# Start-up order of the input projection: a run of TensorE matmuls before the first transposes, and the x transposes moved into the first column group's k loop

A Trainium2 kernel in Tile, reviewed for correctness before it was run.

## The reference

~~~python
import math
import jax, jax.numpy as jnp
from jax import lax
import numpy as np
D_MODEL = 2048
BATCH = 1
SEQ = 256
DEPTH = 1
DN_HEAD_DIM = 128
DN_HEADS = (D_MODEL // 2) // DN_HEAD_DIM
DN_WIDTH = DN_HEADS * DN_HEAD_DIM
CONV_WIDTH = 4
CHUNK = 64
POOL_WINDOWS = (2, 4, 8, 16)
POOL_GROUPS = len(POOL_WINDOWS)
POOL_WIDTH = D_MODEL - DN_WIDTH
POOL_GROUP_DIM = POOL_WIDTH // POOL_GROUPS
MIX_WIDTH = DN_WIDTH + POOL_WIDTH
IN_COLS = 4 * DN_WIDTH + 2 * DN_HEADS + POOL_WIDTH
N_EXPERTS = 16
N_GROUPS = 4
EXPERTS_PER_GROUP = N_EXPERTS // N_GROUPS
TOP_K = 2
D_EXPERT = 1024
DISPATCH_BLOCK = 128
PLE_DIM = 256
ALPHA = (2.0 * DEPTH) ** 0.25
BETA_INIT = (8.0 * DEPTH) ** -0.25
LN_EPS = 1e-5
RMS_EPS = 1e-6
kernel_name = "hybrid_deltanet_pool_groupmoe_deepnorm"
def layer_norm(x, g, b):
    xf = x.astype(jnp.float32)
    mu = jnp.mean(xf, -1, keepdims=True)
    var = jnp.mean(jnp.square(xf - mu), -1, keepdims=True)
    y = (xf - mu) * lax.rsqrt(var + LN_EPS) * g.astype(jnp.float32) + b.astype(jnp.float32)
    return y.astype(x.dtype)
def l2norm(t):
    return t * lax.rsqrt(jnp.sum(t * t, -1, keepdims=True) + RMS_EPS)
def causal_conv_silu(x, w):
    S = x.shape[1]
    xp = jnp.pad(x, ((0, 0), (CONV_WIDTH - 1, 0), (0, 0)))
    y = xp[:, 0:S] * w[0]
    for j in range(1, CONV_WIDTH):
        y = y + xp[:, j:j + S] * w[j]
    return jax.nn.silu(y)
def chunk_gated_delta_rule(q, k, v, beta, g):
    B, S, H, Dk = q.shape
    Dv = v.shape[-1]
    N = S // CHUNK
    def to_chunks(t):
        t = jnp.moveaxis(t, 2, 1)
        return t.reshape((B, H, N, CHUNK) + t.shape[3:])
    q = to_chunks(l2norm(q) * (Dk ** -0.5))
    k = to_chunks(l2norm(k))
    v = to_chunks(v)
    beta = to_chunks(beta)
    g = to_chunks(g)
    gam = jnp.cumsum(g, -1)
    ci = jnp.arange(CHUNK)
    incl = ci[:, None] >= ci[None, :]
    strict = ci[:, None] > ci[None, :]
    decay = jnp.exp(jnp.where(incl, gam[..., :, None] - gam[..., None, :], -jnp.inf))
    kb = k * beta[..., None]
    a = jnp.where(strict, jnp.einsum('bhnid,bhnjd->bhnij', kb, k) * decay, 0.0)
    lhs = a + jnp.eye(CHUNK, dtype=a.dtype)
    rhs = jnp.concatenate([v * beta[..., None], kb * jnp.exp(gam)[..., None]], -1)
    sol = lax.linalg.triangular_solve(lhs, rhs, left_side=True, lower=True, unit_diagonal=True)
    u, w = sol[..., :Dv], sol[..., Dv:]
    attn_qk = jnp.einsum('bhnid,bhnjd->bhnij', q, k) * decay
    q_dec = q * jnp.exp(gam)[..., None]
    k_dec = k * jnp.exp(gam[..., -1:] - gam)[..., None]
    chunk_decay = jnp.exp(gam[..., -1])
    def step(state, inp):
        qd, kd, wc, uc, aqk, cd = inp
        v_new = uc - jnp.einsum('bhck,bhkv->bhcv', wc, state)
        o = jnp.einsum('bhck,bhkv->bhcv', qd, state) + jnp.einsum('bhij,bhjv->bhiv', aqk, v_new)
        state = state * cd[..., None, None] + jnp.einsum('bhck,bhcv->bhkv', kd, v_new)
        return state, o
    xs = (jnp.moveaxis(q_dec, 2, 0), jnp.moveaxis(k_dec, 2, 0), jnp.moveaxis(w, 2, 0),
          jnp.moveaxis(u, 2, 0), jnp.moveaxis(attn_qk, 2, 0), jnp.moveaxis(chunk_decay, 2, 0))
    state0 = jnp.zeros((B, H, Dk, Dv), jnp.float32)
    _, o = lax.scan(step, state0, xs)
    o = jnp.moveaxis(o, 0, 2).reshape(B, H, S, Dv)
    return jnp.moveaxis(o, 1, 2)
def gated_deltanet_group(qkv_raw, z, b_raw, a_raw, conv_w, a_log, dt_bias, norm_w):
    B, S, _ = qkv_raw.shape
    qkv = causal_conv_silu(qkv_raw, conv_w).astype(jnp.float32)
    q, k, v = jnp.split(qkv, 3, axis=-1)
    q = q.reshape(B, S, DN_HEADS, DN_HEAD_DIM)
    k = k.reshape(B, S, DN_HEADS, DN_HEAD_DIM)
    v = v.reshape(B, S, DN_HEADS, DN_HEAD_DIM)
    beta = jax.nn.sigmoid(b_raw.astype(jnp.float32))
    g = -jnp.exp(a_log.astype(jnp.float32)) * jax.nn.softplus(a_raw.astype(jnp.float32) + dt_bias.astype(jnp.float32))
    o = chunk_gated_delta_rule(q, k, v, beta, g)
    o = o * lax.rsqrt(jnp.mean(o * o, -1, keepdims=True) + RMS_EPS) * norm_w.astype(jnp.float32)
    o = o * jax.nn.silu(z.astype(jnp.float32).reshape(B, S, DN_HEADS, DN_HEAD_DIM))
    return o.reshape(B, S, DN_WIDTH).astype(qkv_raw.dtype)
def multiscale_pool_group(u, w_pool, scale):
    B, S, _ = u.shape
    ug = u.astype(jnp.float32).reshape(B, S, POOL_GROUPS, POOL_GROUP_DIM)
    cs = jnp.cumsum(ug, axis=1)
    t = jnp.arange(S)
    outs = []
    for gi, win in enumerate(POOL_WINDOWS):
        csg = cs[:, :, gi]
        shifted = jnp.pad(csg[:, :S - win], ((0, 0), (win, 0), (0, 0)))
        cnt = jnp.minimum(t + 1, win).astype(jnp.float32)
        outs.append((csg - shifted) / cnt[None, :, None] - ug[:, :, gi])
    d = jnp.stack(outs, axis=2)
    y = jnp.einsum('bsgc,gcd->bsgd', d, w_pool.astype(jnp.float32))
    return (y.reshape(B, S, POOL_WIDTH) * scale.astype(jnp.float32)).astype(u.dtype)
def grouped_top2_moe(h, w_router, b_router, w_gate, w_up, w_down):
    T, D = h.shape
    TK = T * TOP_K
    logits = h.astype(jnp.float32) @ w_router.astype(jnp.float32) + b_router.astype(jnp.float32)
    probs = jax.nn.softmax(logits, -1).reshape(T, N_GROUPS, EXPERTS_PER_GROUP)
    group_score = jnp.sum(lax.top_k(probs, TOP_K)[0], -1)
    g_sel = jnp.argmax(group_score, -1)
    in_group = jnp.take_along_axis(probs, g_sel[:, None, None], axis=1)[:, 0]
    top_p, top_i = lax.top_k(in_group, TOP_K)
    expert_idx = g_sel[:, None] * EXPERTS_PER_GROUP + top_i
    gate = top_p / jnp.sum(top_p, -1, keepdims=True)
    flat_e = expert_idx.reshape(-1).astype(jnp.int32)
    flat_tok = jnp.repeat(jnp.arange(T, dtype=jnp.int32), TOP_K)
    flat_w = gate.reshape(-1)
    order = jnp.argsort(flat_e)
    se = flat_e[order]
    counts = jnp.bincount(flat_e, length=N_EXPERTS).astype(jnp.int32)
    start = jnp.cumsum(counts) - counts
    pcounts = (counts + DISPATCH_BLOCK - 1) // DISPATCH_BLOCK * DISPATCH_BLOCK
    pend = jnp.cumsum(pcounts)
    pstart = pend - pcounts
    dest = pstart[se] + jnp.arange(TK, dtype=jnp.int32) - start[se]
    n_rows = TK + N_EXPERTS * DISPATCH_BLOCK
    n_blocks = n_rows // DISPATCH_BLOCK
    src_tok = jnp.full((n_rows,), T, jnp.int32).at[dest].set(flat_tok[order])
    src_w = jnp.zeros((n_rows,), jnp.float32).at[dest].set(flat_w[order])
    block_start = jnp.arange(n_blocks, dtype=jnp.int32) * DISPATCH_BLOCK
    block_e = jnp.minimum(jnp.searchsorted(pend, block_start, side='right'), N_EXPERTS - 1)
    h_pad = jnp.concatenate([h, jnp.zeros((1, D), h.dtype)], 0)
    x_rows = h_pad[src_tok].reshape(n_blocks, DISPATCH_BLOCK, D)
    def expert_rows(args):
        xb, e = args
        hid = jax.nn.silu(xb @ w_gate[e]) * (xb @ w_up[e])
        return hid @ w_down[e]
    y_rows = lax.map(expert_rows, (x_rows, block_e)).reshape(n_rows, D)
    y_rows = y_rows * src_w[:, None].astype(y_rows.dtype)
    out = jax.ops.segment_sum(y_rows, src_tok, num_segments=T + 1)
    return out[:T]
def setup_inputs(seed: int = 0) -> dict:
    key = jax.random.key(seed)
    ks = jax.random.split(key, 24)
    f32 = jnp.float32
    nrm = lambda k, shape: jax.random.normal(k, shape, f32)
    dt = jnp.exp(jax.random.uniform(ks[5], (DEPTH, DN_HEADS), f32, math.log(1e-3), math.log(1e-1)))
    return {
        "x": nrm(ks[0], (BATCH, SEQ, D_MODEL)),
        "p": nrm(ks[1], (DEPTH, BATCH, SEQ, PLE_DIM)),
        "w_in": nrm(ks[2], (DEPTH, D_MODEL, IN_COLS)) * D_MODEL ** -0.5,
        "conv_w": nrm(ks[3], (DEPTH, CONV_WIDTH, 3 * DN_WIDTH)) * CONV_WIDTH ** -0.5,
        "a_log": jnp.log(jax.random.uniform(ks[4], (DEPTH, DN_HEADS), f32, 1.0, 16.0)),
        "dt_bias": dt + jnp.log(-jnp.expm1(-dt)),
        "dn_norm_w": 1.0 + 0.02 * nrm(ks[6], (DEPTH, DN_HEAD_DIM)),
        "pool_w": nrm(ks[7], (DEPTH, POOL_GROUPS, POOL_GROUP_DIM, POOL_GROUP_DIM)) * POOL_GROUP_DIM ** -0.5,
        "pool_scale": 1.0 + 0.1 * nrm(ks[8], (DEPTH, POOL_WIDTH)),
        "w_out": nrm(ks[9], (DEPTH, MIX_WIDTH, D_MODEL)) * (MIX_WIDTH ** -0.5 * BETA_INIT),
        "ln1_g": 1.0 + 0.02 * nrm(ks[10], (DEPTH, D_MODEL)),
        "ln1_b": 0.02 * nrm(ks[11], (DEPTH, D_MODEL)),
        "w_router": nrm(ks[12], (D_MODEL, N_EXPERTS)) * D_MODEL ** -0.5,
        "b_router": 0.01 * nrm(ks[13], (N_EXPERTS,)),
        "w_e_gate": nrm(ks[14], (DEPTH, N_EXPERTS, D_MODEL, D_EXPERT)) * D_MODEL ** -0.5,
        "w_e_up": nrm(ks[15], (DEPTH, N_EXPERTS, D_MODEL, D_EXPERT)) * D_MODEL ** -0.5,
        "w_e_down": nrm(ks[16], (DEPTH, N_EXPERTS, D_EXPERT, D_MODEL)) * (D_EXPERT ** -0.5 * BETA_INIT),
        "ln2_g": 1.0 + 0.02 * nrm(ks[17], (DEPTH, D_MODEL)),
        "ln2_b": 0.02 * nrm(ks[18], (DEPTH, D_MODEL)),
        "w_ple_proj": nrm(ks[19], (DEPTH, PLE_DIM, D_MODEL)) * (PLE_DIM ** -0.5 * BETA_INIT),
        "w_ple_gate": nrm(ks[20], (DEPTH, D_MODEL, D_MODEL)) * D_MODEL ** -0.5,
    }
def reference(x, p, w_in, conv_w, a_log, dt_bias, dn_norm_w, pool_w, pool_scale, w_out,
              ln1_g, ln1_b, w_router, b_router, w_e_gate, w_e_up, w_e_down, ln2_g, ln2_b,
              w_ple_proj, w_ple_gate):
    B, S, D = x.shape
    splits = [3 * DN_WIDTH, 4 * DN_WIDTH, 4 * DN_WIDTH + DN_HEADS, 4 * DN_WIDTH + 2 * DN_HEADS]
    for i in range(DEPTH):
        proj = x @ w_in[i]
        qkv_raw, z, b_raw, a_raw, u = jnp.split(proj, splits, axis=-1)
        y_dn = gated_deltanet_group(qkv_raw, z, b_raw, a_raw, conv_w[i], a_log[i], dt_bias[i], dn_norm_w[i])
        y_pool = multiscale_pool_group(u, pool_w[i], pool_scale[i])
        mix = jnp.concatenate([y_dn, y_pool], -1) @ w_out[i]
        x = layer_norm(ALPHA * x + mix, ln1_g[i], ln1_b[i])
        ffn = grouped_top2_moe(x.reshape(B * S, D), w_router, b_router,
                               w_e_gate[i], w_e_up[i], w_e_down[i]).reshape(B, S, D)
        x = layer_norm(ALPHA * x + ffn, ln2_g[i], ln2_b[i])
        x = x + jax.nn.sigmoid(x @ w_ple_gate[i]) * (p[i] @ w_ple_proj[i])
    return x
_drawn_inputs = setup_inputs
def setup_inputs(seed=0):
    import zlib
    import numpy as np
    out = dict(_drawn_inputs(seed))
    spreads = {}
    factors = {'dn_norm_w': 3.555, 'ln2_g': 2.948, 'ln2_b': 2.963}
    for name, (base, spread) in spreads.items():
        noise = np.random.default_rng([zlib.crc32(name.encode()), seed]).standard_normal(out[name].shape)
        drawn = base * np.exp(spread * noise) if base else spread * noise
        out[name] = __import__('jax').numpy.asarray(drawn.astype(out[name].dtype))
    for name, factor in factors.items():
        out[name] = (out[name] * factor).astype(out[name].dtype)
    return out
~~~

## The kernel before

This version passed the check below.

Parts that the change does not touch are left out, as marked.

~~~python
import math
from collections import deque
from itertools import chain
from contextlib import ExitStack
import concourse.bass as bass
import concourse.tile as tile
from concourse import mybir
from concourse.bass import ds
F32 = mybir.dt.float32
F32R = mybir.dt.float32r
I32 = mybir.dt.int32
AF = mybir.ActivationFunctionType
ALU = mybir.AluOpType
AX = mybir.AxisListType
PSUM = bass.MemoryType.PSUM
D = 2048
S = 256
NB = S // 128
NE = 16
DE = 1024
PLE = 256
SL = 64
FAR = 4096.0
KC = D // 128
LOOK = 3
LOOKP = 2
B0, B1 = 5, 1
RING, HTS, HLN, OVER = 5, 3, 6, 4
SW, ADDV = 6, (7,)
GATES, KEEP, GSP, GHP, CR, CE, CY, GY = (9, 13, 15, 18), (22, 24, 26, 28), (8, 30), (11, 60), 24, 26, 2, 0
G0, G1 = 14, 15
DA, DS, DU, DT, DV, DW, DR, DN = (6, 8), (12, 10), (3, 3), (4, 4), (6, 2), (3, 3), (4, 4), (14, 8)
DH = 128
NH = 8
CONV = 4
ALPHA = 2.0 ** 0.25
LN_EPS = 1e-5
RMS_EPS = 1e-6
def trunk(tc, x, p, w_in, conv_w, a_log, dt_bias, dn_norm_w, pool_w, pool_scale, w_out,
# ... lines 40 to 43 left out
    with es:
        es.enter_context(tc.manual_schedule())
        const = es.enter_context(tc.tile_pool(name="const", bufs=1, side="left"))
        rawH = es.enter_context(tc.tile_pool(name="rawH", bufs=4, side="left"))
        head = ExitStack()
        es.push(head)
        hconst = head.enter_context(tc.tile_pool(name="hconst", bufs=1, side="left"))
        ident = const.tile([128, 128], F32, name="ident")
        gt, onesr = (hconst.tile([128, 128], F32R, name=n) for n in ("gt", "onesr"))
        shift = hconst.tile([128, 128], F32, name="shift")
        le = hconst.tile([128, 128], F32, name="le")
        ones = hconst.tile([128, 128], F32, name="ones")
        pair = hconst.tile([128, 128], F32, name="pair")
        nc.gpsimd.memset(ones, 1.0)
        nc.gpsimd.affine_select(ident, ones, pattern=[[-1, 128]], base=0, channel_multiplier=1,
                                compare_op=ALU.is_equal, fill=0.0)
        nc.gpsimd.affine_select(shift, ones, pattern=[[-1, 128]], base=-1, channel_multiplier=1,
# ... lines 61 to 67 left out
        LEVELS = (2, 4, 8, 16, 32, 64)
        lev = hconst.tile([128, len(LEVELS), 64], F32, name="lev")
# ... lines 70 to 76 left out
        mhalf = const.tile([128, 1], F32, name="mhalf")
# ... lines 78 to 80 left out
        slot = const.tile([128, SL], F32, name="slot")
        nc.gpsimd.iota(slot, pattern=[[1, SL]], base=0, channel_multiplier=0, allow_small_or_imprecise_dtypes=True)
        tri4 = const.tile([128, 4, 4], F32, name="tri4")
        nc.gpsimd.memset(tri4, 1.0)
        nc.gpsimd.affine_select(tri4, tri4, pattern=[[1, 4], [-1, 4]], base=0, channel_multiplier=0,
                                compare_op=ALU.is_gt, fill=0.0)
        invt = hconst.tile([128, 16], F32, name="invt")
        nc.gpsimd.iota(invt, pattern=[[1, 16]], base=1, channel_multiplier=0, allow_small_or_imprecise_dtypes=True)
        def rsqrt(dst, src):
            n = 1
# ... lines 91 to 93 left out
        hlH = head.enter_context(tc.tile_pool(name="hlH", bufs=8, side="left"))
        ypool = head.enter_context(tc.tile_pool(name="ypool", bufs=1, side="left"))
        yh = ypool.tile([128, KC, S], F32R, name="yh")
        yl = ypool.tile([128, KC, S], F32R, name="yl")
        mix = ExitStack()
        head.push(mix)
        dn = mix.enter_context(tc.tile_pool(name="dn", bufs=1, side="right"))
        post = ExitStack()
        pp = post.enter_context(tc.tile_pool(name="pp", bufs=4, space=PSUM))
        pd = mix.enter_context(tc.tile_pool(name="pd", bufs=4, space=PSUM))
        xh = dn.tile([128, KC, S], F32R, name="xh")
        xl = dn.tile([128, KC, S], F32R, name="xl")
        def t256(name):
            return dn.tile([128, 272], F32, name=name, tag="t256", bufs=6)
        def t512(name):
            return dn.tile([128, 4, 128], F32, name=name, tag="t512", bufs=4)
        def t1k(name):
            return dn.tile([128, 4, 256], F32, name=name, tag="t1k", bufs=10)
        def psd(name):
            return pd.tile([128, 512], F32, name=name, tag="psd")
# ... lines 114 to 118 left out
        ready_k = []
        def xpose(k):
            ready_k.extend((k, k + 1))
            ps = psd("xt")
            for j in range(2):
                for t in range(NB):
                    d = (k + j) % 8 * 128
                    nc.tensor.transpose(ps[:, j * 256 + t * 128:j * 256 + (t + 1) * 128],
                                        xs[t][k // 8].rearrange("p a b -> p (a b)")[:, d:d + 128], ident)
            dst = xh[:, k:k + 2].rearrange("p a b -> p (a b)")
            nc.scalar.copy(dst, ps)
            nc.vector.tensor_sub(xl[:, k:k + 2].rearrange("p a b -> p (a b)"), ps, dst)
        dtb = dn.tile([128, NH], F32, name="dtb")
        alg = dn.tile([128, NH], F32, name="alg")
        col = dn.tile([128, 105], F32, name="col")
        beta = dn.tile([128, NB, NH], F32, name="beta")
        g = dn.tile([128, NB, NH], F32, name="g")
        gs = dn.tile([128, 2, NB, NH], F32, name="gs")
        def gates():
            wba = t256("wba")[:, 0:256].rearrange("p (k c) -> p k c", c=16)
            ba = dn.tile([128, KC, 32], F32R, name="ba", tag="t512", bufs=4)
            sa = dn.tile([128, NB, NH], F32, name="sa")
            sb = dn.tile([128, NB, NH], F32, name="sb")
            s2 = dn.tile([128, NB, NH], F32, name="s2")
# ... lines 143 to 149 left out
            for _ in range(G0):
                yield
            ps = psd("cols")
            nc.tensor.transpose(ps[:, 0:105], rows[0:105, 0:128], ident[0:105, 0:105])
            yield
            nc.vector.tensor_copy(col[:, 96:104], ps[:, 96:104])
# ... lines 156 to 163 left out
            for _ in range(G1):
                yield
            while len(ready_k) < KC:
                yield
            ps = psd("ba")
            for k in range(KC):
                nc.tensor.matmul(ps[0:32, 0:256], ba[:, k], xh[:, k], start=(k == 0), stop=False, skip_group_check=True)
                nc.tensor.matmul(ps[0:16, 0:256], ba[:, k, 0:16], xl[:, k], start=False, stop=(k == KC - 1), skip_group_check=True)
                if k % 4 == 3:
                    yield
# ... lines 174 to 177 left out
            yield
            ps = psd("ba")
            for t in range(NB):
                nc.tensor.transpose(ps[:, t * 32:(t + 1) * 32], bas[0:32, t * 128:(t + 1) * 128], ident[0:32, 0:32])
            yield
            pq = ps[:, 0:64].rearrange("p (t a c) -> p t a c", t=NB, c=16)
# ... lines 184 to 209 left out
            gr = dn.tile([128, NB, NH], F32R, name="gr")
# ... lines 211 to 213 left out
        def delta(hg, st):
            mm = lambda *a, **k: nc.tensor.matmul(*a, **k, skip_group_check=True)
            hs = slice(4 * hg, 4 * hg + 4)
            while "kn" not in st:
                yield
            qT, kT = st["q"], st["k"]
            for _ in range(DA[hg]):
                yield
            ps = psd("nrm")
            for c, s in enumerate(("qn", "kn")):
                for h in range(4):
                    for t in range(NB):
                        n = (c * NB + t) * 4 + h
                        nc.tensor.matmul(ps[:, n:n + 1], st[s][h][:, t * 128:(t + 1) * 128], ones[:, 0:1], start=True, stop=True)
                    if h % 2:
                        yield
            yield
            r = dn.tile([128, 2, NB, 4], F32, name="r", bufs=2)
# ... lines 232 to 235 left out
            ck = dn.tile([128, NB, 4], F32, name="ck", bufs=2)
            nc.gpsimd.tensor_tensor(ck, r[:, 1], beta[:, :, hs], op=ALU.mult)
            def sources(h):
                R = [dn.tile([128, 768], F32R, name="R", tag="R", bufs=2) for _ in range(2)]
# ... lines 240 to 248 left out
            for _ in range(DS[hg]):
                yield
            ps = psd("cks")
            mm(ps[:, 0:8], shift, ck.rearrange("p t h -> p (t h)"), start=True, stop=True)
            cks = dn.tile([128, 4, NB], F32, name="cks", bufs=2)
            nc.vector.tensor_copy(cks, ps[:, 0:8].rearrange("p (t h) -> p h t", t=NB))
            Bm = dn.tile([128, 4, 384], F32, name="Bm")
            Am = dn.tile([128, 4, 384], F32, name="Am")
            for h in range(4):
                if h % 2 == 0:
                    R = src
                    pA, pB = psd("pA"), psd("pB")
                    for n in range(2):
                        mm(pA, gt, R[n][:, 0:512], start=(n == 0), stop=False)
# ... lines 263 to 268 left out
                    R = src = None
                    if h == 0:
                        src = sources(2)
                    E = dn.tile([128, 768], F32, name="E", bufs=2)
# ... lines 273 to 277 left out
                for dst, m in ((Bm[:, h], kT), (Am[:, h], qT)):
                    pS = psd("pS")
                    mm(pS[:, 0:256], kT[:, h, 0:128], m[:, h], start=True, stop=False)
                    mm(pS[:, 256:384], kT[:, h, 128:256], m[:, h, 128:256], start=False, stop=True)
                    yield
                    nc.vector.scalar_tensor_tensor(dst[:, 0:256], pS[:, 0:256], r[:, 1, 0, h:h + 1], E[:, x0:x0 + 256],
# ... lines 284 to 291 left out
            U = t1k("U").rearrange("p a (b i) -> p a b i", i=128)
            T = t1k("T").rearrange("p a (b i) -> p a b i", i=128)
            Bd = Bm.rearrange("p h (a i) -> p h a i", i=128)[:, :, 0:3:2]
            nc.vector.tensor_tensor(U, Bd, pair[:, None, None, :].to_broadcast([128, 4, 2, 128]), op=ALU.mult)
            E = None
            yield
            nc.gpsimd.tensor_tensor(U, U, cks[:, :, :, None].to_broadcast([128, 4, NB, 128]), op=ALU.mult)
            for _ in range(DU[hg]):
                yield
            nc.vector.tensor_tensor(U, U, ident[:, None, None, :].to_broadcast([128, 4, 2, 128]), op=ALU.add)
            U8 = U.rearrange("p a b i -> p (a b) i")
            T8 = T.rearrange("p a b i -> p (a b) i")
# ... lines 304 to 315 left out
            for n, b in enumerate(LEVELS):
                m, nm = nm, None
                ev = T8.rearrange("p u (m two b) -> p u m two b", two=2, b=b)[:, :, :, 0, :]
                pz = psd("pz").rearrange("p (u c) -> p u c", c=64)
                for u in range(8):
                    nc.tensor.matmul(pz[:, u], B8[u], ev[:, u], start=True, stop=True)
                    if u == 3:
                        yield
                yield
                Z = t512("Z").rearrange("p a b -> p (a b)").rearrange("p (u c) -> p u c", c=64)
# ... lines 326 to 329 left out
                for _ in range(2):
                    yield
                pt = psd("pt").rearrange("p (u c) -> p u c", c=64)
                for u in range(8):
                    nc.tensor.matmul(pt[:, u], U8[:, u], Z[:, u], start=True, stop=True)
                    if u == 3:
                        yield
# ... lines 337 to 352 left out
            T = T8 = ev = None
# ... lines 354 to 357 left out
            for t in range(NB):
                pv_ = psd("pv").rearrange("p (h i) -> p h i", i=128)
                for h in range(4):
                    nc.tensor.transpose(pv_[:, h], vT[:, h, t * 128:(t + 1) * 128], ident)
                yield
                nc.vector.tensor_tensor(bv[:, 4 * t:4 * t + 4], pv_, beta[:, t, hs, None].to_broadcast([128, 4, 128]), op=ALU.mult)
# ... lines 364 to 366 left out
            def solve(lhs, rhs):
                pn = psd("pn").rearrange("p (h i) -> p h i", i=128)
                for h in range(4):
                    nc.tensor.matmul(pn[:, h], lhs(h), rhs[:, h], start=True, stop=True)
                return pn
            pn = solve(lambda h: U8[:, 2 * h], bv)
# ... lines 373 to 392 left out
            for t in range(NB):
                po = psd("po").rearrange("p (h i) -> p h i", i=128)
                for h in range(4):
                    nc.tensor.matmul(po[:, h], Am[:, h, 128 * t:128 * t + 128], v1[:, h], start=True, stop=(t == 0))
                    if t:
                        nc.tensor.matmul(po[:, h], Am[:, h, 256:384], v2[:, h], start=False, stop=True)
                    if h == 1 and t:
                        yield
                yield
# ... lines 402 to 408 left out
            ro = dn.tile([128, 8], F32, name="ro", bufs=2)
# ... lines 410 to 419 left out
            for hp in range(2):
                po = psd("po2").rearrange("p (h i) -> p h i", i=256)
                for h in range(2):
                    for t in range(NB):
                        nc.tensor.transpose(po[:, h, t * 128:(t + 1) * 128], os_[:, 4 * t + 2 * hp + h], ident)
                yield
                yield
# ... lines 427 to 433 left out
        def pool_group(gi, us):
# ... lines 435 to 454 left out
            for o in range(2):
                ps = psd("pu")
                for c in range(2):
                    nc.tensor.matmul(ps[:, 0:256], pw_[:, (gi % 2) * 2 + c, o * 128:(o + 1) * 128], ds_[c][:, 0:256],
# ... lines 459 to 466 left out
        inv = dn.tile([128, 16], F32, name="inv")
# ... lines 468 to 478 left out
        def conv(kind, hg, h0, ps):
# ... lines 480 to 497 left out
            for h in hp:
                dst = st[hg][kind + "_"][:, h]
                nc.vector.scalar_tensor_tensor(dst, th[h][:, 0:256], 1.0, acc[h][:, 0:256], op0=ALU.add, op1=ALU.mult)
                if kind != "v":
                    sq = dn.tile([128, 256], F32, name="sq2", bufs=8)
# ... lines 503 to 519 left out
                nc.vector.scalar_tensor_tensor(st[hg]["z_"][:, h], th[h][:, 0:256], 1.0, hz[h][:, 0:256],
                                               op0=ALU.add, op1=ALU.mult)
            if h0 == 2:
                st[hg]["z"] = st[hg].pop("z_")
        def uin(hg, h0, ps):
            us = [t256("u"), t256("u")]
            for c in range(2):
                nc.gpsimd.memset(us[c][:, 0:16], 0.0)
                nc.scalar.copy(us[c][:, 16:272], ps[:, c])
            gi = 2 * hg + h0 // 2
            if gi % 2 == 0:
                w = rawH.tile([128, 4, 256], F32, name="raw", tag="raw")
                nc.sync.dma_start(w, pool_w[gi:gi + 2].rearrange("g (c p) d -> p (g c) d", p=128))
                pw[gi // 2] = w
            yield
            pools.append(pool_group(gi, us))
        def evac(kind, hg, h0, ps):
            return zgate(hg, h0, ps) if kind == "z" else uin(hg, h0, ps) if kind == "u" else conv(kind, hg, h0, ps)
        base = {"q": 0, "k": 1024, "v": 2048, "z": 3072, "u": 4112}
        order = [("q", 0), ("k", 0), ("v", 0), ("z", 0), ("q", 1), ("k", 1), ("v", 1), ("u", 0), ("u", 1), ("z", 1)]
        raws = deque([lambda: rawH.tile([128, 2, 512], F32, name="raw", tag="raw")])
        def stream(srcs):
            for s in srcs:
                raws.rotate(1)
                raw = raws[0]()
                nc.sync.dma_start(raw, s.rearrange("(k p) c -> p k c", p=128))
                hi = hlH.tile([128, 2, 512], F32R, name="hi", tag="hl")
                lo = hlH.tile([128, 2, 512], F32R, name="lo", tag="hl")
                for k in range(2):
                    nc.scalar.copy(hi[:, k], raw[:, k])
                    nc.vector.tensor_sub(lo[:, k], raw[:, k], hi[:, k])
                    yield (hi, lo)
        def win_srcs():
            for kind, hg in order:
                c = base[kind] + 512 * hg
                for k in range(0, KC, 2):
                    yield w_in[k * 128:(k + 2) * 128, c:c + 512]
        def wout_srcs():
            for cs, ks in wout_order:
                for c in cs:
                    for k in ks:
                        yield w_out[k * 128:(k + 2) * 128, c * 512:(c + 1) * 512]
        wout_order = [((0, 1), (8, 10, 12, 14, 0, 2)), ((0, 1), (4, 6)), ((2,), range(0, KC, 2)), ((3,), range(0, KC, 2))]
        ws = stream(chain(win_srcs(), wout_srcs()))
        ready = deque()
        for n in range(LOOK):
            xload(n)
            xpose(2 * n)
            for _ in range(2):
                ready.append(next(ws))
        for gidx, (kind, hg) in enumerate(order):
            if kind == "q":
                bg.append(delta(hg, st[hg]))
            banks = [pp.tile([128, 2, 256], F32, name="pp", tag="pp") for _ in range(2)]
            for k0 in range(0, KC, 2):
                if gidx == 0:
                    if LOOK + k0 // 2 < 4:
                        xload(LOOK + k0 // 2)
                    if k0 + 2 * LOOK < KC:
                        xpose(k0 + 2 * LOOK)
                hi, lo = ready[0]
                for bk in range(2):
                    nxt = next(ws, None)
                    if nxt:
                        ready.append(nxt)
                    for h in (2 * bk, 2 * bk + 1):
                        hc = slice(h * 128, (h + 1) * 128)
                        o = banks[bk][:, h % 2]
                        for k in range(2):
                            kk = k0 + k
                            first = kk == 0 and h % 2 == 0
                            last = kk == KC - 1
                            for n, (a, b) in enumerate(((hi, xh), (hi, xl), (lo, xh))):
                                nc.tensor.matmul(o, a[:, k, hc], b[:, kk], start=(first and n == 0), stop=(last and n == 2),
                                                 skip_group_check=True)
                        if h % 2 and k0 == KC - 2:
                            evs.append(evac(kind, hg, h - 1, banks[bk]))
                        step()
                ready.popleft()
                ready.popleft()
            if gidx == 0:
                xs = None
        acc = {}
        def wout(c, ks, first, last):
            if first:
                acc[c] = [pp.tile([128, 512], F32, name="pp", tag="pp") for _ in range(NB)]
            for k0 in ks:
                hi, lo = ready[0]
                for k in range(2):
                    nxt = next(ws, None)
                    if nxt:
                        ready.append(nxt)
                    for t in range(NB):
                        ts_ = slice(t * 128, (t + 1) * 128)
                        for n, (a, b) in enumerate(((yh, hi), (yh, lo), (yl, hi))):
                            nc.tensor.matmul(acc[c][t], a[:, k0 + k, ts_], b[:, k], start=(first and k0 == ks[0] and k == 0 and n == 0),
                                             stop=(last and k0 == ks[-1] and k == 1 and n == 2))
                        step()
                ready.popleft()
                ready.popleft()
        for c in (0, 1):
            wout(c, wout_order[0][1], True, False)
        while evs or pools or bg:
            step()
        mix.close()
        SLOTS = {"ring": (RING, 2), "ht": (HTS, 2), "pre": (8, 1), "raw": (4, 1), "X": (4, 1), "hl": (HLN, 1), "R": (1, 4)}
        tok = es.enter_context(tc.tile_pool(name="tok", bufs=1, side="right"))
        hl = es.enter_context(tc.tile_pool(name="hl", bufs=HLN, side="right"))
        spool = {n: es.enter_context(tc.tile_pool(name=n, bufs=SLOTS[n][0], side="right")) for n in ("ring", "pre")}
        spool["raw"] = rawH
        x1 = tok.tile([128, NB, D], F32, name="x1", tag="x1")
        def slot_tile(tag, dtype=F32):
# ... lines 632 to 634 left out
            if tag == "R":
                return keep.tile([128, NB * D], dtype, name="R", tag="R")
            if tag == "X":
                return keep_tile("lent", dtype)[:, 0:1024]
            return spool[tag].tile([128, 1024 * n], dtype, name=tag, tag=tag, bufs=bufs)
        raws.append(lambda: slot_tile("pre").rearrange("p (k c) -> p k c", k=2))
        def hl_tile(name, dtype=F32):
            return hl.tile([128, 1040], dtype, name=name, tag="hl")[:, 0:1024]
        def n16(name):
            return const.tile([128, NB, NE], F32, name=name)
        pm_ = post.enter_context(tc.tile_pool(name="pm", bufs=3, space=PSUM))
        plg = post.enter_context(tc.tile_pool(name="plg", bufs=1, space=PSUM))
        def pm():
            return pm_.tile([128, 512], F32, name="pm", tag="pm")
# ... lines 649 to 655 left out
        for n, v in enumerate((ln1_g, ln1_b, ln2_g, ln2_b)):
            nc.scalar.dma_start(cols[n * KC:(n + 1) * KC, 0:128], v.rearrange("(b c) -> b c", c=128))
        for n, v in enumerate((ln1_g, ln1_b)):
            nc.scalar.dma_start(cols[n * 8:(n + 1) * 8, 640:896], v.rearrange("(b c) -> b c", c=256))
        all1, below = cols[:, 128:256], cols[:, 256:384]
        nc.gpsimd.tensor_copy(all1, ones)
        nc.gpsimd.tensor_tensor(below, le, ident, op=ALU.subtract)
        lncol = const.tile([128, 4, KC], F32, name="lncol")
        ln1p = const.tile([128, 2, 2, 8], F32, name="ln1p")
        gw, bw = (const.tile([128, NE], F32, name=n) for n in ("gw", "bw"))
        def router_weights():
            for _ in range(8):
                yield
            ps = pm()
            nc.tensor.transpose(ps[:, 0:64], cols[0:64, 0:128], ident[0:64, 0:64])
            for j in range(2):
                nc.tensor.transpose(ps[:, 64 + j * 16:80 + j * 16], cols[0:16, 640 + j:896:2], ident[0:16, 0:16])
            yield
            nc.vector.tensor_copy(lncol.rearrange("p a k -> p (a k)"), ps[:, 0:64])
            nc.vector.tensor_copy(ln1p.rearrange("p j n q -> p (j n q)"), ps[:, 64:96])
            for n, v in enumerate((wg1, wb1)):
                nc.vector.tensor_tensor(v, wr, lncol[:, n, :, None].to_broadcast([128, KC, NE]), op=ALU.mult)
                nc.vector.tensor_reduce(sums[:, n], v.rearrange("p k e -> p e k"), axis=AX.X, op=ALU.add)
                yield
            yield
            ps = pm()
            nc.tensor.matmul(ps[:, 0:32], all1, sums.rearrange("p a e -> p (a e)"), start=True, stop=True)
            yield
            yield
# ... lines 685 to 697 left out
        def begin(tag):
# ... lines 699 to 703 left out
            for i in range(0, n, 2):
                a, b = srcs[i], srcs[min(i + 1, n - 1)]
                if n > 1 and a[0] == b[0] == "rows" and a[1:3] == b[1:3]:
                    load(rows256(a[1], slice(a[2], a[2] + 256)), raw[:, i * 1024:(i + 2) * 1024])
                    continue
# ... lines 709 to 712 left out
        stats = const.tile([128, NB, 4, 6], F32, name="stats")
        pL = plg.tile([128, NB, NE], F32, name="pL")
        def mixed(c, xr, acc):
# ... lines 716 to 722 left out
            for t in range(NB):
                ps = pm()
                for j in range(4):
                    d = c * 512 + j * 128
                    nc.tensor.transpose(ps[:, j * 128:(j + 1) * 128], x1[:, t, d:d + 128], ident)
                nc.scalar.copy(xT[:, t].rearrange("p k c -> p (k c)"), ps)
                yield
            for t in range(NB):
                for j in range(4):
                    nc.tensor.matmul(pL[:, t], xT[:, t, j], wg1[:, 4 * c + j], start=(c == 0 and t == 0 and j == 0),
                                     stop=(c == 3 and j == 3), skip_group_check=True)
                yield
        bg.append(router_weights())
# ... lines 736 to 738 left out
        for cs, ks in wout_order[1:]:
            for c in cs:
                xr = slot_tile("pre").rearrange("p (t c) -> p t c", t=NB)
                nc.sync.dma_start(xr, x[:, c * 512:(c + 1) * 512].rearrange("(t p) c -> p t c", p=128))
                for k0 in ks:
                    wout(c, (k0,), c > 1 and k0 == ks[0], k0 == ks[-1])
                    if (c == 2 and k0 % 4 == 2 or c == 3) and len(loaded) < 2 * RING:
                        begin("ring")
                bg.append(mixed(c, xr, acc.pop(c)))
# ... lines 748 to 753 left out
        def layer_stats(tag):
            mv = const.tile([128, NB, 2], F32, name="mv" + tag)
            rs = const.tile([128, NB], F32, name="rs" + tag)
# ... lines 757 to 762 left out
        def busy(n):
            ps = pm()
            for _ in range(n):
                nc.tensor.matmul(ps, ident, rw[:, 0:512], start=True, stop=True)
        busy(B0)
        nmr = const.tile([128, NB], F32, name="nmr")
# ... lines 769 to 775 left out
        c2 = [const.tile([128, NB], F32, name=f"c2{i}") for i in range(3)]
        q4 = [cols[:, n:n + 128].rearrange("p (n i j) -> p n i j", i=4, j=4) for n in (384, 512)]
        g4 = [const.tile([128, 8], F32, name=f"g4{i}") for i in range(2)]
# ... lines 779 to 807 left out
        ps = pm().rearrange("p (a e) -> p a e", e=NE)
        nc.tensor.matmul(ps[:, 0], below, M[:, 0], start=True, stop=True)
        nc.tensor.matmul(ps[:, 1], all1, M[:, 0], start=True, stop=False)
        nc.tensor.matmul(ps[:, 1], below, M[:, 1], start=False, stop=True)
        nc.tensor.matmul(ps[:, 2], all1, M[:, 0], start=True, stop=False)
        nc.tensor.matmul(ps[:, 2], all1, M[:, 1], start=False, stop=True)
        busy(B1)
        nc.vector.tensor_scalar(posx, M, -FAR, FAR, op0=ALU.mult, op1=ALU.add)
# ... lines 816 to 830 left out
        nbk = const.tile([128, NE], F32, name="nbk")
        cnt = const.tile([128, NE], F32, name="cnt")
        ntot = const.tile([128, 1], F32, name="ntot")
        ntoti = const.tile([128, 1], I32, name="ntoti")
        head.close()
        keep = es.enter_context(tc.tile_pool(name="keep", bufs=1, side="left"))
        evac = es.enter_context(tc.tile_pool(name="evac", bufs=6, side="right"))
        def keep_tile(name, dtype=F32):
            return keep.tile([128, 1040], dtype, name=name, tag="X", bufs=4)
# ... lines 840 to 852 left out
        def onehot(q):
            P = keep.tile([128, NB, 2, SL], F32, name="P", tag="P", bufs=2)
# ... lines 855 to 862 left out
        psum = es.enter_context(tc.tile_pool(name="psum", bufs=4, space=PSUM))
        def pa():
            return psum.tile([128, 512], F32, name="pa", tag="pa")
        def pt():
            return psum.tile([128, 512], F32, name="pt", tag="pt")
        def evac_tile(dtype=F32):
            return evac.tile([128, 512], dtype, name="evac", tag="evac")
        HALVES = (slice(0, SL), slice(SL, 128))
# ... lines 871 to 892 left out
        def gather(P, X):
# ... lines 894 to 903 left out
            def turned(c):
                ps = pt()
                for i in range(4):
                    d = c % 2 * 512 + i * 128
                    nc.tensor.transpose(ps[:, i * 128:(i + 1) * 128], xg[c // 2][:, d:d + 128], ident)
                return ps
            def put(c, ps):
# ... lines 911 to 942 left out
        def hidden(raws, out, tile=hs_tile, temp=evac_tile):
            tr = []
            yield
            for raw in raws:
                ps = pt()
                for f in range(4):
                    nc.tensor.transpose(ps[:, f * 128:(f + 1) * 128], raw[:, f * 128:(f + 1) * 128], ident)
                    if f % 2 == 1:
                        yield
# ... lines 952 to 963 left out
        def gu_matmuls(acc, X, kk, w):
            for h, v in enumerate(HALVES):
                nc.tensor.matmul(acc[v], X(kk), w[:, h * 512:(h + 1) * 512], start=(kk == 0), stop=(kk == KC - 1))
        gs = const.tile([128, NE // 2], F32, name="gs")
        Xs = [x_tiles()]
# ... lines 969 to 972 left out
        lna = const.tile([128, 2, KC], F32, name="lna")
        def residual():
            nc.vector.tensor_scalar(lna, lncol[:, 0:2], ALPHA, None, op0=ALU.mult)
            for c in range(4):
                cs = slice(c * 512, (c + 1) * 512)
                for a in range(2):
# ... lines 979 to 983 left out
                    for k in range(4):
                        nc.tensor.transpose(ps[:, k * 128:(k + 1) * 128], gc[:, k], ident)
                    gc = None
                    yield
# ... lines 988 to 996 left out
        icnt = const.tile([128, 1], F32, name="icnt")
        nc.gpsimd.memset(icnt, 0.0)
        sm = [v[:, 0] for v in (pr, sel, w4, M)]
        s1 = [const.tile([128, NB], F32, name=f"s1{i}") for i in range(4)]
        ei = const.tile([128, 1], I32, name="ei")
        gv = const.tile([128, 1], F32, name="gv")
        sum_ = lambda o, v: nc.vector.tensor_reduce(o, v, axis=AX.X, op=ALU.add)
        def overflow():
            trips = nc.values_load(ntoti[0:1, 0:1], min_val=0, max_val=(2 * S - 1) // (SL + 1))
            with tc.If(trips > 0, preferred_fallthrough_block=False), tc.For_i(0, trips, 1):
# ... lines 1007 to 1048 left out
                for w in (wg, wu):
                    acc = pa()
                    for kk in range(KC):
                        src = rows256(w, ds(e * D + kk // 2 * 256, 256))[:, kk % 2:kk % 2 + 1]
                        gu_matmuls(acc, lambda kk: Xv[:, kk], kk, load(src, hl_tile("raw")))
# ... lines 1054 to 1058 left out
                for t in range(NB):
                    nc.tensor.transpose(ps[0:SL, t * 128:(t + 1) * 128], Pv[:, t], ident)
                Cv = hl_tile("Cv", F32R)[:, 0:S]
                nc.scalar.copy(Cv[0:SL], ps[0:SL, 0:S])
                nc.scalar.copy(Cv[SL:128], ps[0:SL, 0:S])
                misc = tri = Pv = ps = None
                for c in range(4):
                    cs = slice(c * 512, (c + 1) * 512)
                    Y = pa()
# ... lines 1068 to 1083 left out
                    Y = yy = None
# ... lines 1085 to 1088 left out
        CH = [(0, 512), (512, 512), (1024, 512), (1536, 256), (1792, 256)]
        LAST = len(CH) - 1
        FINE = 2
        EMB = {32 * 9 + 12: (0, 1), 32 * 11 + 12: (2, 3)}
        left = len(todo)
        plain, todo = todo, deque()
        for i, v in enumerate(plain, NE * 2 * KC - left):
            for n in EMB.get(i, ()):
                todo.append((("cols", cols_src(w_ple_proj, 0, PLE, n * 512, 512)), "split"))
# ... lines 1098 to 1101 left out
        for c, (c0, w) in enumerate(CH):
# ... lines 1103 to 1105 left out
            if c:
                p0, pw_ = CH[c - 1]
                per = 1024 // pw_
                if c > FINE:
                    for n, i in enumerate(GATES if c == LAST else spread(KC // per, *GSP)):
                        plan.setdefault(i, []).append(("gate", n * per, cols_src(w_ple_gate, p0, pw_, n * per * 128, per * 128)))
                else:
                    for cb, i in enumerate(spread(KC, *GHP)):
                        if cb % per == 0:
                            plan.setdefault(i, []).append(("hold", cb, cols_src(w_ple_gate, p0, pw_, cb * 128, per * 128)))
# ... lines 1116 to 1196 left out
        def combine_cols(q, bank):
            P = onehot(q)
# ... lines 1199 to 1206 left out
            for t in range(NB):
                nc.tensor.transpose(ps[:, t * 128:(t + 1) * 128], P[:, t].rearrange("p n s -> p (n s)"), ident)
            for _ in range(3):
                yield
# ... lines 1211 to 1225 left out
        def embed_in():
# ... lines 1227 to 1231 left out
            for k in range(2):
                for t in range(NB):
                    nc.tensor.transpose(ps[:, k * S + t * 128:k * S + (t + 1) * 128], raw[:, t * PLE + k * 128:t * PLE + (k + 1) * 128], ident)
            raw = None
            yield
# ... lines 1237 to 1245 left out
        def embed(n, w):
            for t in range(NB):
# ... lines 1248 to 1250 left out
                for k in range(2):
                    for i, (a, b) in enumerate(products(pT, w)):
                        nc.tensor.matmul(ps, a[:, k * S + t * 128:k * S + (t + 1) * 128], b[:, k * 512:(k + 1) * 512],
                                         start=(k == 0 and i == 0), stop=(k == 1 and i == 2))
                ends.append(embed_out(PP[t][:, n * 512:(n + 1) * 512], ps))
                ps = None
# ... lines 1257 to 1259 left out
        for e in range(NE):
# ... lines 1261 to 1266 left out
            if e % 2 == 0:
                X = Xs[q]
# ... lines 1269 to 1273 left out
            if e == NE - 1:
                C = tok.tile([128, 4096], F32R, name="C", tag="x1")
                late2 = [C[:, 2048 + n * 1024:3072 + n * 1024] for n in range(2)]
                C = C[:, 0:2048].rearrange("p (e s) -> p e s", s=S)
# ... lines 1278 to 1282 left out
            for m in range(2):
                if e == 0 and m == 1:
                    first = None
                if e == OVER and m == 1:
# ... lines 1287 to 1289 left out
                    r0 = keep.tile([128, NB, D], F32, name="r0", tag="R")
# ... lines 1291 to 1293 left out
                acc = pa()
                for kk in range(KC):
                    if e == m == 0 and kk in (0, 4):
                        next(first)
                    for n in EMB.get(32 * e + KC * m + kk, ()):
                        embed(n, next_piece()[0])
                    with_piece(gu_matmuls, acc, own, kk)
# ... lines 1301 to 1304 left out
        X = own = None
# ... lines 1306 to 1308 left out
        stats2 = const.tile([128, NB, LAST + 1, 6], F32, name="stats2")
        def combine(c, e, Y):
# ... lines 1311 to 1316 left out
            Y = None
# ... lines 1318 to 1326 left out
            for t in range(NB):
                for n in range(2):
                    nc.tensor.matmul(pR[c][t], C[:, e, t * 128:(t + 1) * 128], yy[n], start=(e == 0 and n == 0 and (t == 0 or w == 512)),
                                     stop=(e == NE // 2 - 1 and n == 1), skip_group_check=True)
            if e == NE // 2 - 1:
                yield
# ... lines 1333 to 1337 left out
        def rt_tile(dtype):
            return hl.tile([128, 1040], dtype, name="rT", tag="hl")[:, 0:4 * (S + 2)].rearrange("p (k s) -> p k s", k=4)
        def chunk_end(c):
# ... lines 1341 to 1356 left out
            yield
            for k0 in range(0, kn, 2):
                yield
                ps = pt()
                for k in range(2):
                    for t in range(NB):
                        d = c0 + (k0 + k) * 128
                        nc.tensor.transpose(ps[:, k * S + t * 128:k * S + (t + 1) * 128], r0[:, t, d:d + 128], ident)
                yield
                for k in range(2):
                    kk = c0 // 128 + k0 + k
                    v = ps[:, k * S:(k + 1) * S]
                    nc.scalar.activation(rT[c][0][:, k0 + k, 0:S], v, AF.Copy, scale=g2[:, kk:kk + 1])
# ... lines 1370 to 1425 left out
        PARTS = (0, 32, 64)
        rows = []
        def column_rows():
            rows.extend(late_tile(F32R) for _ in range(2))
            lnr = const.tile([128, 2, 2, 2], F32R, name="lnr")
# ... lines 1431 to 1455 left out
        for c, (c0, w) in enumerate(CH):
# ... lines 1457 to 1478 left out
            for e in range(NE // 2):
                while c * (NE // 2) + e - 2 > done[0]:
                    step()
                Y = pa()[:, 0:w]
# ... lines 1483 to 1505 left out
                Y = None
# ... lines 1507 to 1549 left out
        warm = const.tile([128, 1], F32, name="warm")
# ... lines 1551 to 1607 left out
_INS = ["x", "p", "w_in", "conv_w", "a_log", "dt_bias", "dn_norm_w", "pool_w", "pool_scale", "w_out", "ln1_g", "ln1_b",
        "w_router", "b_router", "w_e_gate", "w_e_up", "w_e_down", "ln2_g", "ln2_b", "w_ple_proj", "w_ple_gate"]
_LAYERS = {"p": 2, "w_router": 0, "b_router": 0}
def kernel(**inputs):
# ... lines 1612 to 1616 left out
    for name in _INS:
# ... lines 1618 to 1620 left out
        args.append(nc.dram_tensor(f"in_{name}", a.shape, mybir.dt.from_np(a.dtype), kind="ExternalInput").ap())
    out = nc.dram_tensor("out", (S, D), F32, kind="ExternalOutput").ap()
# ... lines 1623 to 1627 left out
~~~

## The change

The start of the kernel is bound by the first loads, so TensorE should be busy and clocked up before real work reaches it. Sixteen small matmuls on the identity fill that time. Only the first pair of x blocks is transposed up front. Each later pair is transposed one k step before the projection matmuls need it, between the two output banks, so the transposes no longer stand in front of the first matmuls.

~~~diff
--- before.py
+++ after.py
@@ -561,11 +561,16 @@
                         yield w_out[k * 128:(k + 2) * 128, c * 512:(c + 1) * 512]
         wout_order = [((0, 1), (8, 10, 12, 14, 0, 2)), ((0, 1), (4, 6)), ((2,), range(0, KC, 2)), ((3,), range(0, KC, 2))]
         ws = stream(chain(win_srcs(), wout_srcs()))
         ready = deque()
+        ps = psd("warm")
+        for n in range(16):
+            nc.tensor.matmul(ps[:, 0:128], ident, ident, start=True, stop=True)
+        ps = None
         for n in range(LOOK):
             xload(n)
-            xpose(2 * n)
+            if n == 0:
+                xpose(0)
             for _ in range(2):
                 ready.append(next(ws))
         for gidx, (kind, hg) in enumerate(order):
             if kind == "q":
@@ -574,12 +579,12 @@
             for k0 in range(0, KC, 2):
                 if gidx == 0:
                     if LOOK + k0 // 2 < 4:
                         xload(LOOK + k0 // 2)
-                    if k0 + 2 * LOOK < KC:
-                        xpose(k0 + 2 * LOOK)
                 hi, lo = ready[0]
                 for bk in range(2):
+                    if gidx == 0 and bk and k0 + 2 < KC:
+                        xpose(k0 + 2)
                     nxt = next(ws, None)
                     if nxt:
                         ready.append(nxt)
                     for h in (2 * bk, 2 * bk + 1):
~~~

## The check

The check is the build for the chip, then a run in the instruction-level simulator with its race detector on. The run must end, and the outputs must be finite and agree with the reference within bounds. The ways it can end:

A. it passes
B. a data race: two accesses to the same memory (SBUF, PSUM or DRAM) that nothing orders, a PSUM bank conflict among them
C. a semaphore race: a wait that different increments can meet, or an increment or clear that is not ordered with a wait and can change what the wait sees
D. deadlock or hang: instructions wait on each other for ever, whether the build finds the cycle, the simulator stops, or the run times out
E. NaN or inf turns up in an output or on the way
F. wrong values: finite, but they differ from the reference by more than the check allows
G. a read of memory that was never written or still holds another tile's data, or an access out of bounds
H. the build refuses the kernel: no space, an operand or instruction that the hardware rules do not allow, or a check of the builder such as low-precision accumulation
I. the chip stops the program with an error

## The review, before the run

**Coverage of xh and xl.** The old order issued `xpose` 0, 2, 4 up front and `xpose(k0 + 2 * LOOK)` for 6 to 14. The new order issues `xpose(0)` up front and `xpose(k0 + 2)` at `bk == 1` for k0 = 0 to 12, which gives 2, 4, ..., 14. Each pair is written exactly once. Iteration k0 reads `b[:, kk]` for kk = k0 and k0+1. Those were transposed in iteration k0-2, or up front for k0 = 0. No read precedes its write in program order.

**Source tiles.** `xload` 0 to 2 still run in the start loop and `xload(3)` at k0 = 0, ahead of the `bk` loop. Every `xpose` now comes at the same place relative to its load or later. The body of `xload` is not shown, but any order it needed still holds. `xs = None` runs after the whole of gidx 0, and the last transpose is at k0 = 12, so the tiles are still held.

**The gates generator.** It is the only visible reader of xh outside the main loop during this phase, and `while len(ready_k) < KC` guards it. `ready_k` reaches 16 at `xpose(14)`, now after 6·4 + 2 = 26 calls of `step()` instead of 16. Gates must first yield G0 + G1 = 29 times and a little more. At one advance per step the wait is already met when gates reaches it. If `step()` advances faster, gates only waits. Its results `beta` and `g` are needed by `delta`, which waits for `"kn"`, after the k group (gidx 1, 64 steps). The body of `step()` is not shown, so this is the place that deserves the least trust.

**PSUM slots.** `pd` has 4 one-bank slots and `pp` the other 4. "warm" takes one and is dropped by `ps = None`. `xpose` takes one and drops it on return. Gates holds "cols" across its yields, and both "cols" and "ba" for a moment at the reassignment. `delta` is still waiting for `"kn"`. At most three are live, so four are enough.

**The warm matmuls.** `ident` is F32, fully written by `affine_select` before this point, and used as both operands. The output is 128 columns within one bank. Each matmul is its own start/stop group, issued on one engine in order. The result is never read, as in `busy()` of the passing version, so an unread PSUM tile is accepted. Slot reuse by a later `psd` tile starts with TensorE writes again and is ordered by the release.

**Accumulation bits.** The transposes now fall between the matmuls of `banks[0]` and `banks[1]`, while both accumulate (at k0 = 0 only `banks[0]` does). The Trainium skill's PSUM page says a first matmul clears bits only in its own 2 KiB bank. The transposes write a `pd` bank and the accumulators are `pp` banks, so no partial sum is lost. Transposes already interleaved with these groups before the change.

**Cyclic waits.** `hlH` has 8 slots. Three pairs are ready and a fourth is being filled, so 8 tiles are in use. The old pair is dropped at `hi, lo = ready[0]`, before the next `next(ws)`. This is unchanged. The ScalarE copy in `xpose(k0 + 2)` waits for transposes emitted before it. The matmuls of k0+2 wait for copies emitted before them. The stream copy into a reused `hl` slot waits for matmuls of the previous k0. Every wait points back in program order, so manual scheduling closes no cycle.

**PSUM reads in xpose.** `tensor_sub` reads `ps` after `scalar.copy` because it also reads `dst`. The two engines do not read the bank together. This is unchanged.

**Names and scope.** `ps` and `n` were already locals of `trunk`, and the nested functions shown bind their own. The tile name "warm" recurs in the `const` pool later, but names such as "gs" and "R" already recur across pools.

**Numerics.** The same products run in the same accumulation order, and the split of x into xh and xl is the same.

Chances: A 94%, B 1%, C 0.5%, D 2%, E 0.3%, F 0.7%, G 0.8%, H 0.5%, I 0.2%.

Forecast: A

## The result

The version passed the check. It also gave the right result on a Trainium2 chip.

## Which parts matter

Each of these was run through the same check:

- the change without its part at lines 565 to 567 (from `for n in range(LOOK):`) of the kernel before: passed the check

## Why

The version passes because each moved transpose still comes before its first reader, and each new PSUM write goes to a bank that holds no open sum.

**Every pair is written, and in time.** `xpose(0)` runs in the start loop. `if gidx == 0 and bk and k0 + 2 < KC:` is true at `bk == 1` for k0 = 0, 2, ..., 12, so `xpose(k0 + 2)` covers 2 to 14. The matmuls of trip k0 read `b[:, kk]` for k0 and k0 + 1, which were written one trip earlier or up front.

The lead is now one trip. Calling `xpose(k0)` at `bk == 1` would have been too late, because the `bk == 0` matmuls of that trip would already have read unwritten columns of `xh` and `xl`, which the simulator fills with NaN. Keeping the old offset `k0 + 2 * LOOK` with only pair 0 up front would have left pairs 2 and 4 unwritten. Neither slip was run.

**Transposes amid two open sums.** At `bk == 1` both `banks` are accumulating from k0 = 2 on (at k0 = 0 only `banks[0]` is). The transposes write a `psd` tile from `pd`, while the sums lie in `pp` tiles. The Trainium skill's PSUM page says that a starting matmul clears the written-bits only of its own 2 KiB bank, over the quadrants it writes, so the sums survive. A starting write to a scratch area inside an accumulator's bank would have lost partial sums without an error on the chip (not run).

**Slots of `pd`.** The pool has four. "warm" is last used by the sixteenth matmul, before any other tile of the tag is asked for. `xpose` drops its tile on return, and `gates` can hold "cols" and "ba" together for a moment. That makes at most three live tiles in the shown code of this phase. A reused slot waits for the last users of its earlier tile (the `tensor_sub` of an earlier `xpose`, a warm matmul or an instruction of `gates`), which stand earlier in code order and in the shown code wait on instructions earlier still. No cycle arises.

**The other reader of `xh`.** `gates` waits at `while len(ready_k) < KC`, and each `xpose` adds two entries. Eight calls make exactly 16, and the last comes after 6 · 4 + 2 = 26 calls of `step()`, against 16 before the change.

**The run with a part left out.** Without the part at lines 565 to 567, there are no warm matmuls, and pairs 0, 2 and 4 are transposed up front. The loop then transposes 2 and 4 again, before trips 2 and 4 read them, and writes the same values. That run passed, so neither the warm matmuls nor the shorter prologue is needed for correctness.

In that run `ready_k` holds repeats: 6 entries up front and 2 per trip, so it reaches 16 at `xpose(10)`, after 4 · 4 + 2 = 18 steps, with pairs 12 and 14 unwritten. It passed all the same, which suggests that `gates` reaches its last four k blocks only after `xpose(14)` is issued, whatever the guard says. That is an inference, since the body of `step()` is left out.

**What is not settled.** The bodies of `xload` and `step()` are left out, so their part rests on the passing runs. The run with a part left out tests the moved `xpose` call without the rest of the change; no run tests the rest of the change without the moved call, and no timing is shown.

## On a chip

The change is recorded as giving the right result on a Trainium2 chip, so correctness there does not rest on the simulator alone. Whether sixteen matmuls bring the array to full clock stays open: the Trainium skill's TensorE page ties that to a free-running activity window of about 3.4 µs, and no timing is shown.

## The review in hindsight

The forecast of A was right. The deciding step was listing which pairs are transposed and when: "Iteration k0 reads `b[:, kk]` for kk = k0 and k0+1. Those were transposed in iteration k0-2, or up front for k0 = 0." The second support was the separation of `pd` from `pp` for transposes that fall between two open accumulations.

The place it trusted least, the `gates` guard, was counted correctly: 26 steps against 16, with at least 29 yields before the guard. The review left the speed of `step()` open and noted that a faster one would only make `gates` wait. That holds because the eight calls never repeat a pair. The review did not say that the guard counts entries, not distinct blocks. This does not matter in the changed version, but in the run with lines 565 to 567 left as they were the guard is met before the last two pairs are written, though that run passed.

## What to carry to other kernels

When a producer is moved closer to its consumer inside a pipelined loop, list the indices it now covers, from the prologue and from each trip, and set each beside the first trip that reads it. Then look for other readers of the same buffer and check what their guard really counts. If the moved work makes a starting write to PSUM between matmuls of an open sum, confirm that it uses another bank or other quadrants, because a starting matmul clears the written-bits of its whole bank in the quadrants it writes.
